# A change to a kernel

A Trainium2 kernel in raw Bass. Each change is traced through the code before it is run; then its result is given, and at the end why.

## The inputs

From the reference program:

~~~python
D_MODEL = 1024
BATCH = 1
SEQ = 1024
DEPTH = 2
HEAD_DIM = 64
Q_HEADS = 8
KV_HEADS = 2
GROUP = Q_HEADS // KV_HEADS
ATTN_WIDTH = Q_HEADS * HEAD_DIM
KV_WIDTH = KV_HEADS * HEAD_DIM
WINDOW = 128
BLOCK = 128
POOL_WIDTH = D_MODEL - ATTN_WIDTH
POOL_WINDOWS = (2, 4, 8, 16)
POOL_GROUPS = len(POOL_WINDOWS)
POOL_GC = POOL_WIDTH // POOL_GROUPS
EVEN_IN = ATTN_WIDTH + 2 * KV_WIDTH + ATTN_WIDTH + POOL_WIDTH + POOL_WIDTH
EVEN_MIX = ATTN_WIDTH + POOL_WIDTH
CONV_WIDTH = D_MODEL
CONV_K = 31
ODD_IN = 3 * CONV_WIDTH
EPS = 1e-6
NEG = -1e30
N_EVEN = (DEPTH + 1) // 2
N_ODD = DEPTH // 2
DEPTH_2 = 1
N_META = 16
D_MIX = D_MODEL
D_ATTN = D_MIX // 2
N_ATTN_HEADS = D_ATTN // HEAD_DIM
D_CONV = D_MIX - D_ATTN
N_CONV_GROUPS = D_CONV // HEAD_DIM
CONV_WIDTH_2 = 3
D_FF = 4 * D_MODEL
Q_BLOCK = 128
EPS_2 = 1e-5
NEG_INF = -1e30
D_IN_PROJ = 3 * D_ATTN + N_ATTN_HEADS + 3 * D_CONV
_drawn_inputs = setup_inputs
def setup_inputs(seed=0):
    out = dict(first_inputs(seed))
    for name, value in second_inputs(seed + 1).items():
        if name != "x":
            out[name + "_2"] = value
    return out
def setup_inputs(seed=0):
    import zlib
    import numpy as np
    out = dict(_drawn_inputs(seed))
    spreads = {}
    factors = {'a_sinks': 3.003,
     'c_ln_b': 3.596,
     'norm_mix_g_2': 3.249,
     'out_norm_g_2': 40.784,
     'norm_mlp_g_2': 12.432,
     'final_norm_g_2': 19.163}
    for name, (base, spread) in spreads.items():
        noise = np.random.default_rng([zlib.crc32(name.encode()), seed]).standard_normal(out[name].shape)
        drawn = base * np.exp(spread * noise) if base else spread * noise
        out[name] = __import__('jax').numpy.asarray(drawn.astype(out[name].dtype))
    for name, factor in factors.items():
        out[name] = (out[name] * factor).astype(out[name].dtype)
    return out
~~~

## The kernel

This version passes the check below. Parts that the changes do not touch are left out, as marked.

~~~python
from contextlib import ExitStack
import concourse.bass as bass
from concourse import mybir
ALU = mybir.AluOpType
ACT = mybir.ActivationFunctionType
AX = mybir.AxisListType
F32 = mybir.dt.float32
F32R = mybir.dt.float32r
BF16 = mybir.dt.bfloat16
I32 = mybir.dt.int32
P = 128
S = 1024
D = 1024
KD = D // P
NB = S // P
HALF = 512
HD = 64
HEADS = 8
GROUP = 4
META = 16
# ... lines 21 to 28 left out
QK_SCALE = HD ** -0.5
# ... lines 30 to 34 left out
C_OUT2 = C_IN2 + 25
C_MLP = C_OUT2 + KD
# ... lines 37 to 46 left out
WORDER = list(range(C_IN0, C_OUT0))
# ... lines 48 to 69 left out
P_REST = len(WORDER)
# ... lines 71 to 73 left out
WORDER += list(range(C_OUT2, C_MLP))
# ... lines 75 to 90 left out
USE = {C_IN0 + n: USE0 + n for n in range(18)}
USE.update({c: USE0 + 18 + n for n, c in enumerate(REST)})
USE.update({C_OUT2 + n: USE0 + 18 + len(REST) + n for n in range(KD)})
USE_MLP = USE0 + 18 + len(REST) + KD
X_IN0, X_OUT0, X_IN1, X_OUT1, X_IN2, X_MLP = 0, (8, 16), (24, 32), (40, 56), (48, 64), 72
# ... lines 96 to 114 left out
def pieces(lo, hi):
    while lo < hi:
        end = min(hi, (lo // HALF + 1) * HALF)
        yield lo, end
        lo = end
def build(nc, x, meta, weights, gains, taps, pool_w, pool_scale, conv_w, b_f, sinks, final_g, out):
    with ExitStack() as ctx:
# ... lines 122 to 132 left out
        X = fixed("X", [P, KD, S])
# ... lines 134 to 163 left out
        SMALL = fixed("SMALL", [P, 96])
        area = top[0]
        assert area + 75904 <= nc.sbuf_usable_end, (area, nc.sbuf_usable_end)
        XTOK = at("XTOK", [P, NB, D], area)
# ... lines 168 to 172 left out
        VT0 = at("VT0", [P, NB, P], o_xh)
        BIAS = at("BIAS", [P, HEADS, 2 * P], o_xh + 4096)
        YT0 = at("YT0", [P, 2, GROUP * HD], o_xh + 12288)
# ... lines 176 to 189 left out
        QL2 = at("QL2", [P, 4, S], area + 33536, F32R)
# ... lines 191 to 195 left out
        QH2 = at("QH2", [P, S], area + 49920, F32R)
# ... lines 197 to 203 left out
        QQ = [at(f"QQ{e}", [P, S], o_s[e] + 4608, F32R) for e in range(2)]
        QM = [at(f"QM{e}", [P, S], o_s[e] + 8704, F32R) for e in range(2)]
        VX = at("VX", [P, NB + 1, 4, 3 * HD], o_x)
        SQ2 = [at(f"SQ2_{n}", [P, HALF], o_xh + 43008 + 2048 * n) for n in range(2)]
        PT2 = [at(f"PT2_{n}", [P, HALF], o) for n, o in enumerate((o_xh + 47104, o_rb, o_rb + 2048))]
        HN = at("HN", [P, 2, HD], o_dist + 512)
# ... lines 210 to 224 left out
        def bank(b, n=1):
            return PS[:, b * HALF:(b + n) * HALF]
        def sem(name):
            return ctx.enter_context(nc.semaphore(name))
        x_in = [sem(f"x_in{b}") for b in range(NB)]
# ... lines 230 to 237 left out
        psum_full = sem("psum_full")
# ... lines 239 to 248 left out
        step = Signal(sem("vector_step"))
# ... lines 250 to 299 left out
        cum_hi = sem("cum_hi")
        cum_lo = sem("cum_lo")
        cum_kept = sem("cum_kept")
        ext_init = sem("ext_init")
        vx_init = sem("vx_init")
        kq_hi = sem("kq_hi")
        kq_lo = sem("kq_lo")
        ext_in = [sem("ext_in0"), sem("ext_in1")]
        slot_in = [sem("slot_in0"), sem("slot_in1")]
        mrow_in = [sem("mrow_in0"), sem("mrow_in1")]
        m2_full = sem("m2_full")
        m2_part = sem("m2_part")
# ... lines 312 to 339 left out
        UNITS0 = 2 * NB
        PAIRS = HEADS // 2
# ... lines 342 to 344 left out
        def unit2(n):
            h, r = divmod(n, PER_HEAD)
# ... lines 347 to 358 left out
        for c in range(1, PAIRS):
            for t in range(2 * NB):
                MAXES[2 * PER_HEAD * (c - 1) + 8 + t + t // NB] = (2 * c + t // NB, t % NB)
        TURNS = {2 * PER_HEAD * (c - 1) + n: 2 * c + e for c in range(1, PAIRS) for e, n in ((0, 16), (1, 25))}
        W_DONE = [(psum_full, USE0 + c + 1) for c in range(P_OUT0[0])]
        n = 0
        for p in range(P_OUT0[0], P_REST):
# ... lines 366 to 372 left out
        for uses in [1] * (P_MLP - P_REST) + kinds:
            n += uses
            W_DONE.append((psum_full, n))
        def tokens(h):
            return slice(h * HALF, (h + 1) * HALF)
        def conv_out(h):
            return slice(0, HALF) if h == 0 else slice(TAPS - 1 + HALF, TAPS - 1 + S)
# ... lines 380 to 382 left out
            return bank(JOB[job] % 4)
        def wait_full(eng, job):
            eng.wait_ge(half_full, JOB[job] + 1)
        def wait_freed(eng, job):
            n = JOB[job]
            eng.wait_ge(bank_free[n % 4], n // 4 + 1)
        def freed_by(ins, job):
            ins.then_inc(bank_free[JOB[job] % 4], 1)
# ... lines 391 to 399 stand in the diff
                sp.dma_start(XTOK[:, b, :], x[b * P:(b + 1) * P, :]).then_inc(x_in[b], 16)
            def load(p):
                u = p % NW
                if p >= NW:
                    sp.wait_ge(*W_DONE[p - NW])
                sp.dma_start(WRAW[:, u, :], weights[WORDER[p]]).then_inc(w_in[u], 16)
            def keep_x():
                sp.wait_ge(x_split, X_IN2[1] + KD)
                sp.dma_start(XD[:, 0:4, :], X[:, 0:4, :]).then_inc(x_kept, 16)
                sp.dma_start(XD[:, 4:8, :], X[:, 4:8, :]).then_inc(x_kept, 16)
            def keep_cum():
                sp.wait_ge(cum_hi, 1)
                sp.dma_start(CUMD[:, 0, :], CUMH[:].bitcast(F32)).then_inc(cum_kept, 16)
                sp.wait_ge(cum_lo, 1)
                sp.dma_start(CUMD[:, 1, :], CUML[:].bitcast(F32)).then_inc(cum_kept, 16)
# ... lines 415 to 421 stand in the diff
                    sp.wait_ge(s2_full, 2 * PER_HEAD * (c - 1))
                for e in range(2):
                    own, first = slice(HD * e, HD * (e + 1)), HD * (1 - e)
                    sp.dma_start(KE[r][e][own, 0:L].bitcast(F32), KH2[own, :].bitcast(F32)).then_inc(ext_in[r], 16)
                    sp.dma_start(QE[r][e][own, :].bitcast(F32), QH2[own, :].bitcast(F32)).then_inc(ext_in[r], 16)
                    sp.dma_start(KE[r][e][first:first + 2, 0:L].bitcast(F32), CUMD[2 * c + e]).then_inc(ext_in[r], 16)
# ... lines 428 to 448 stand in the diff
                sp.wait_ge(m2_lo, h + 1)
                sp.dma_start(QM[e][first + 1:first + 2, :].bitcast(F32).rearrange("p (a b) -> p a b", a=NB), MXL[:].bitcast(F32))\
                    .then_inc(mrow_in[e], 16)
            for p in range(P_IN2B + 6):
                load(p)
            keep_x()
            for p in range(P_IN2B + 6, P_REST + 10):
                load(p)
            keep_cum()
            for p in range(P_REST + 10, P_OUT2):
                load(p)
            extended(0)
# ... lines 461 to 471 stand in the diff
            sp.dma_start(X[:, 4:8, :], XD[:, 4:8, :]).then_inc(x_back, 16)
            for p in range(P_OUT2 + 3, P_END):
                load(p)
            sp.wait_ge(psum_full, USE_MLP + 4 + 12 * (NG - 1))
            sp.dma_start(GFIN[:], final_g).then_inc(gfin_in, 16)
            for b in range(NB):
                sp.wait_ge(o_ready, b + 1)
                sp.dma_start(out[b * P:(b + 1) * P, :], OT[:, b % 2, :]).then_inc(stored[b % 2], 16)
            for n in range(2):
                sp.wait_ge(stored[n], 16 * (NB // 2))
        @block.gpsimd
        def _(pool):
# ... lines 484 to 499 left out
            const(g.memset(GROUPS[0:HD, 0:HD], 1.0))
            const(g.memset(GROUPS[HD:P, HD:P], 1.0))
# ... lines 502 to 527 left out
            def ones_and_zeros(t, e):
                first = HD * (1 - e)
                t = t[first:first + HD, :]
# ... lines 531 to 533 left out
            def init_extended(r):
                for e in range(2):
                    first = HD * (1 - e)
                    init(g.memset(KE[r][e][:, L:LP].bitcast(F32), 0.0))
                    init(g.memset(KE[r][e][first:first + HD, :].bitcast(F32), 1.0))
                    init(ones_and_zeros(QE[r][e], e))
            def init_slot(e):
                init(g.memset(KK[e][:, L:LP].bitcast(F32), 0.0))
                init(ones_and_zeros(QM[e], e))
            def initialized(n):
                g.memset(SMALL[:, 95:96], 0.0).then_inc(ext_init, 1)
                pool.wait_ge(ext_init, n)
# ... lines 546 to 558 left out
            for p in range(P_END):
# ... lines 560 to 562 left out
                for b in BUILT.get(p, ()):
                    diagonals(b)
                if p == P_REST + 5:
                    pool.wait_ge(x_kept, 32)
                    g.memset(VX[:, :, :, HD:2 * HD], 1.0).then_inc(vx_init, 1)
                    pool.wait_ge(vx_init, 1)
                    for n in range(2):
                        own = slice(HD * n, HD * (n + 1))
                        other = slice(HD * (1 - n), HD * (2 - n))
                        init(g.memset(HN[own, n, :], 1.0 / HD))
                        init(g.memset(HN[other, n, :], EPS_B / HD))
                if p == P_REST + 9:
                    pool.wait_ge(cum_kept, 32)
                    init_extended(0)
                    initialized(1)
                if p == P_OUT2 + 1:
# ... lines 579 to 587 stand in the diff
        def _(pe):
            full = Signal(psum_full)
            def transposes_in():
                pe.wait_ge(consts, 2)
                for k in range(KD):
                    if k >= 2:
                        pe.wait_ge(evacuated, k - 1)
                    for b in range(NB):
                        if k == 0:
                            pe.wait_ge(x_in[b], 16)
                        last = nc.tensor.transpose(slot(k)[:, b * P:(b + 1) * P],
                                                   XTOK[:, b, k * P:(k + 1) * P], IDENT[:])
                    full.by(last)
            def three(dst, wh, wl, xh, xl, first, last, cols=None):
                for n, (w, v) in enumerate(((wh, xh), (wh, xl), (wl, xh))):
                    for a, b in cols or ((0, HALF), (HALF, S)):
# ... lines 604 to 615 stand in the diff
                        three(bank(4 + c % 2)[:, 0:MA], *w, XHM[:, k, 0:MA], XLM[:, k, 0:MA], k == 0, k == KD - 1,
                              ((0, MA),))
                        m = three(slot(use), *w, XH[:, k, :], XL[:, k, :], k == 0, k == KD - 1,
                                  ((MA - META, HALF), (HALF, S)))
                    else:
                        m = three(slot(use), *w, XH[:, k, :], XL[:, k, :], k == 0, k == KD - 1)
                m.then_inc(psum_full, 1)
            def half_job(p, job, x_ready=None, hooks=()):
# ... lines 624 to 628 left out
                for k in range(KD):
                    for at_k, hook in hooks:
                        if at_k == k:
                            hook()
                    if x_ready is not None:
                        pe.wait_ge(x_split, x_ready + k + 1)
# ... lines 635 to 637 left out
            def front_job(p, job, before, x_ready=None, hooks=()):
# ... lines 639 to 644 left out
                for k in range(KD):
                    for at_k, hook in hooks:
                        if at_k == k:
                            hook()
                    if x_ready is not None:
                        pe.wait_ge(x_split, x_ready + k + 1)
# ... lines 651 to 654 left out
            def norm(n):
                pe.wait_ge(consts, 7)
                pe.wait_ge(sq_added, (KD - 1) * (n + 1))
                for b in range(NB):
                    m = nc.tensor.matmul(bank(6)[0:8, 0:P], COLSEL[:, 7 - b:15 - b], SSUM[:, b * P:(b + 1) * P],
                                         start=b == 0, stop=b == NB - 1)
                m.then_inc(n_sum, 1)
                pe.wait_ge(n_inv, n + 1)
                for b in range(NB):
# ... lines 664 to 678 left out
            def block0():
                pe.wait_ge(evacuated, USE0 + V0 + 1)
                for b in range(NB):
# ... lines 682 to 695 left out
                def scores(t):
                    n, half = divmod(t, 2)
                    r = half * HD
# ... lines 699 to 701 left out
                    for j in range(GROUP):
                        m = nc.tensor.matmul(slot(t)[:, j * 2 * P + k0:(j + 1) * 2 * P],
                                             P0[r:r + HD, Q0 + j, n * P:(n + 1) * P],
                                             P0[r:r + HD, K0, (n - 1) * P + k0:(n + 1) * P],
# ... lines 706 to 717 left out
                def values(t):
                    n, half = divmod(t, 2)
# ... lines 720 to 723 left out
                    for j in range(GROUP):
                        for h in range(first, 2):
                            m = nc.tensor.matmul(bank(6)[:, j * HD:(j + 1) * HD], PT0[:, 2 * j + h, :],
                                                 VT0[:, n - 1 + h, half * HD:(half + 1) * HD],
# ... lines 728 to 758 left out
            def run_taps(b):
                n, part = divmod(b, 6)
                c, h = TAP_GROUPS[n]
                if part == 0:
                    pe.wait_ge(x_split, (X_IN1[1], X_IN2[0])[h] + KD)
# ... lines 764 to 779 left out
            def out0():
# ... lines 781 to 783 left out
                for k in range(KD):
                    hooks = {0: ((4, lambda: half_sum(0, H_POST0)),), 4: ((5, lambda: half_sum(0, H_PRE1)),)}.get(k, ())
                    half_job(P_OUT0[1] + k, (OUT0, k, 1), X_OUT0[1] if k == 0 else None, hooks)
# ... lines 787 to 790 left out
            def in1():
                for i in range(2 * KD):
                    hooks = {0: ((4, lambda: half_sum(1, H_POST0)),),
                             4: ((5, lambda: half_sum(1, H_PRE1)),)}.get(i, ())
                    half_job(P_IN1A + i, ((N_B, N_A)[i % 2], GLU_ORDER[i // 2], 0), X_IN1[0] if i == 0 else None, hooks)
# ... lines 796 to 808 left out
                for i in range(6):
                    hooks = ((2, lambda: half_sum(0, H_LN)),) if i == 2 else ()
                    half_job(P_IN1C + i, ((N_B, N_A)[i % 2], GLU_ORDER[5 + i // 2], 1), None, hooks)
                    if i == 2:
                        half_wide(0, H_LN)
            def out1_in2():
                for k in range(KD):
                    half_job(P_OUT1A + k, (OUT1, k, 0), X_OUT1[0] if k == 0 else None)
                for k in range(KD):
                    hooks = {0: ((6, lambda: half_sum(0, H_POST1)),), 1: ((2, lambda: half_wide(0, H_POST1)),),
                             4: ((1, lambda: half_sum(0, H_MIX)),), 5: ((1, lambda: half_wide(0, H_MIX)),)}.get(k, ())
                    half_job(P_GATEB + k, (N_G, k, 1), None, hooks)
# ... lines 821 to 824 left out
                for c in range(8):
                    front_job(P_IN2A + c, (IN2, c, 0), (IN2, c - 2, 0) if c >= 2 else None,
                              X_IN2[0] if c == 0 else None)
# ... lines 828 to 832 left out
                for c in range(4):
                    hooks = ((4, lambda: half_sum(1, H_POST1)),) if c == 0 else ()
                    front_job(P_KA + c, (IN2, 17 + c, 0), (IN2, 6 + c if c < 2 else 15 + c, 0), None, hooks)
# ... lines 836 to 838 left out
                half_wide(1, H_MIX)
                for i, c in enumerate((*range(8), *range(17, 21))):
                    half_job(P_IN2B + i, (IN2, c, 1), X_IN2[1] if i == 0 else None)
            def max_tile(h, i):
                r, e = (h // 2) % 2, h % 2
                q = QE[r][e][:, i * P:(i + 1) * P]
                hi = META + P * (i + 1)
                if i == 0:
# ... lines 847 to 853 stand in the diff
                    m = nc.tensor.matmul(dst, q, KE[r][e][:, a:b], start=True, stop=True)
                    if b > hi - P:
                        x = max(a, hi - P)
                        m = nc.tensor.matmul(dst[:, x - a:b - a], IDENTB[:], MASKB[:, x - (hi - P):b - (hi - P)],
# ... lines 858 to 864 stand in the diff
            def max_turn(h):
                pe.wait_ge(m2_neg, h + 1)
                nc.tensor.transpose(bank(6)[0:NB, 0:P], SMALL[:, 32:40], IDENT[:]).then_inc(m2_turned, 1)
            def value_turn(n):
                c, g = divmod(n, 3)
                b = 6 + n % 2
                if g == 0:
                    pe.wait_ge(evacuated, USE[C_IN2 + I_V + c] + 1)
                    pe.wait_ge(yc_root, min(c + 3, 4))
                if n >= 2:
                    pe.wait_ge(v2_taken, n - 1)
                for j in range(4 * g, min(4 * g + 4, NB + 1)):
                    w = min(P, L - j * P)
                    m = nc.tensor.transpose(bank(b)[0:w, (j % 4) * P:(j % 4 + 1) * P], VF[c % 2][:, j * P:j * P + w],
                                            IDENT[:])
                m.then_inc(v2_turned, 1)
            def scores(n):
                h, half, tiles, width, first, last = unit2(n)
                r, e = (h // 2) % 2, h % 2
                if n == 0:
                    pe.wait_ge(evacuated, USE[C_OUT2])
                if n % PER_HEAD == 0:
                    pe.wait_ge(slot_in[e], 80 * (h // 2 + 1))
# ... lines 888 to 890 left out
                for j, q0, a, w in tiles:
                    dst = bank((0, 1, 5)[n % 3])[:, a:a + w]
                    keys = slice(P * j, P * (j + 1))
                    nc.tensor.matmul(dst, KK[e][:, keys], QQ[e][:, q0:q0 + w], start=True, stop=False)
                    m = nc.tensor.matmul(dst, KE[r][e][:, keys], QM[e][:, q0:q0 + w], start=False, stop=True)
# ... lines 896 to 901 left out
            def values(n):
                h, half, tiles, width, first, last = unit2(n)
                c, e = divmod(h, 2)
# ... lines 905 to 911 left out
                for j, q0, a, w in tiles:
                    keys = min(P, L - P * j)
                    m = nc.tensor.matmul(o[:, q0 - half * HALF:q0 - half * HALF + w],
                                         VX[0:keys, j, c, HD * e:HD * e + P], PT2[n % 3][0:keys, a:a + w],
# ... lines 916 to 918 left out
            def head_norm(m_):
                h, half = divmod(m_, 2)
                own = slice(HD * (h % 2), HD * (h % 2 + 1))
# ... lines 922 to 924 left out
                nc.tensor.matmul(bank(4)[own, :], HN[:, h % 2, :], SQ2[m_ % 2][:], start=True,
                                 stop=True).then_inc(hn_sum, 1)
            def attention2():
                scores(0)
                ended = {half_end(m_): m_ for m_ in range(2 * HEADS)}
                for n in range(NU):
                    if n + 1 < NU:
                        scores(n + 1)
                    if n in MAXES:
                        max_tile(*MAXES[n])
                    if n in TURNS:
                        max_turn(TURNS[n])
# ... lines 937 to 952 left out
            def out2(n, ks):
                p = P_OUT2 + n
                u, use = p % NW, USE[C_OUT2 + n]
# ... lines 956 to 968 left out
                if ks[-1] == ORDER2[-1]:
                    m.then_inc(psum_full, 1)
            def mlp():
                def first_kind(c, use, g):
                    for j in range(FG):
# ... lines 974 to 982 left out
                        m.then_inc(psum_full, 1)
                def second_kind(c, use, g):
                    gp = g % 2
                    for j in range(FG):
                        cc = c + j
                        pe.wait_ge(w_ready, cc + 1)
                        for e in range(2):
# ... lines 990 to 996 left out
                            m.then_inc(psum_full, 1)
# ... lines 998 to 1006 left out
            def turn_out(use):
                for b in range(NB):
# ... lines 1009 to 1011 left out
                    for k in range(KD):
                        m = nc.tensor.transpose(slot(use + b)[:, k * P:(k + 1) * P], X[:, k, b * P:(b + 1) * P], IDENT[:])
                    m.then_inc(o_turned, 1)
            transposes_in()
            for c in range(18):
                if c == 2:
                    norm(N_PRE0)
                chunk(c, X_IN0)
# ... lines 1020 to 1023 left out
            for n in range(4):
                for b in ((0, 1), (2, 3), (), ())[n]:
                    wait_freed(pe, JOBS[len(JOBS) - 4 + (b - len(JOBS)) % 4])
                chunk(P_REST + n, X_IN2[1])
            heads_conv(0)
            chunk(P_REST + 4, X_IN2[1], True)
            heads_conv(1)
            for n in range(4):
                chunk(P_REST + 5 + n, X_IN2[1], True)
                if n == 0:
                    heads_conv(2)
                else:
                    for t in range(3):
# ... lines 1037 to 1053 stand in the diff
                out2(n, ORDER2[:-1])
            for n in range(2):
                out2(n, ORDER2[-1:])
            for n in range(2, KD):
                out2(n, ORDER2)
            turn_out(mlp())
        @block.scalar
        def _(act):
# ... lines 1062 to 1066 left out
            def hi(k, src, gain):
# ... lines 1068 to 1091 left out
            for k in range(KD):
                act.wait_ge(evacuated, k + 1)
                hi(k, X[:, k, :], G_PRE0)
            for k in range(KD):
                square(N_PRE0, k, X[:, k, :])
# ... lines 1097 to 1101 left out
            for t in range(UNITS0 + 1):
                if t < UNITS0:
                    act.wait_ge(s0_max, t + 1)
                    k0 = P if t < 2 else 0
                    for j in range(GROUP):
                        s = SS0[:, t % 2, j, k0:2 * P]
                        nc.scalar.activation(s, s, ACT.Exp, bias=SMALL[:, 8 * (t % 2) + j:8 * (t % 2) + j + 1],
                                             accum_out=SMALL[:, 16 + 4 * (t % 4) + j:17 + 4 * (t % 4) + j])
                    sk = SMALL[:, 32 + 4 * (t % 4):36 + 4 * (t % 4)]
# ... lines 1111 to 1121 left out
            for h in range(2):
                for k in range(KD):
                    if h == 0 and k == 0:
                        act.wait_ge(ya_ready, UNITS0)
                        act.dma_start(TAPW[:], taps).then_inc(taps_in, 16)
                        act.dma_start(XMT, meta).then_inc(meta_in, 16)
# ... lines 1128 to 1133 left out
            def new_squares(h, e, ks):
                for k in ks:
                    act.wait_ge(h_new[h], KD * (e == H_MIX) + k + 1)
                    half_square(h, e, k, X[:, k, tokens(h)])
# ... lines 1138 to 1147 left out
            for k in range(KD):
                half_out(0, OUT0, H_POST0, k)
                if k == 1:
                    act.wait_ge(meta_in, 16)
                    act.wait_ge(astep.sem, astep.by(nc.scalar.activation(XMT, XMT, ACT.Square,
                                                                        accum_out=SMALL[0:META, 72:73])))
                    act.dma_start(XMT, meta).then_inc(meta_in, 16)
                if k == 3:
                    nc.scalar.activation(SMALL[0:META, 73:74], SMALL[0:META, 72:73], ACT.Sqrt, scale=1.0 / D,
# ... lines 1157 to 1274 left out
            for c in range(4):
                act.wait_ge(evacuated, USE[C_IN2 + I_B + c] + 1)
                nc.scalar.activation(Q2[:, c, :], CU[:, c, META:], ACT.Square).then_inc(yc_sq, 1)
            def value_taken(n):
                c, g = divmod(n, 3)
# ... lines 1280 to 1285 left out
                else:
                    out = VX[0:META, NB, c, :].rearrange("p (b d) -> p b d", b=3)[:, 0:3:2, :]
                    src = bank(6 + n % 2)[0:META, 0:P].rearrange("p (b d) -> p b d", b=2)
                nc.scalar.activation(out, src, ACT.Copy).then_inc(v2_taken, 1)
            for c in range(4):
                act.wait_ge(yc_sum, c + 1)
                nc.scalar.activation(Q2[:, c, :], bank(6, 2), ACT.Sqrt, scale=1.0 / HD,
# ... lines 1293 to 1296 left out
                if c == 1:
                    act.wait_ge(evacuated, USE[C_IN2 + I_F] + 1)
                    z, e = T2[0][0:8, :], T2[1][0:8, :]
                    for f, s, b in ((ACT.Abs, 1.0, 0.0), (ACT.Exp, -1.0, 0.0), (ACT.Ln, 1.0, 1.0)):
                        ins = nc.scalar.activation(e, z if f == ACT.Abs else e, f, scale=s, bias=b)
                        if f == ACT.Ln:
                            ins.then_inc(f_log, 1)
                        else:
                            act.wait_ge(astep.sem, astep.by(ins))
                    act.wait_ge(z_ready, 1)
# ... lines 1307 to 1313 stand in the diff
                        act.wait_ge(slot_in[e], 80 * c)
# ... lines 1315 to 1320 stand in the diff
            def max_hi(h):
                act.wait_ge(m2_turned, h + 1)
                if h >= 1:
                    act.wait_ge(mrow_in[(h - 1) % 2], 32 * ((h - 1) // 2 + 1))
                nc.scalar.activation(MXH[:], bank(6)[0:NB, 0:P], ACT.Copy).then_inc(m2_hi, 1)
            def weights_of(n):
                h, half, tiles, width, first, last = unit2(n)
                act.wait_ge(s2_full, n + 1)
# ... lines 1329 to 1335 left out
                    act.wait_ge(hn_sum, m - 1)
                nc.scalar.activation(SQ2[m % 2][:], bank(2 + m % 2), ACT.Square).then_inc(o2_sq, 1)
            def roots(c):
                act.wait_ge(hn_kept, 4 * (c + 1))
                nc.scalar.activation(K2[:, c, 0:S], K2[:, c, 0:S], ACT.Sqrt).then_inc(hn_root, 1)
            def heads_hi(c):
                act.wait_ge(y2_ready, c + 1)
                nc.scalar.activation(YH[:, c, 0:S], Q2[:, c, :], ACT.Copy).then_inc(y2_hi, 1)
# ... lines 1344 to 1352 stand in the diff
                weights_of(n)
# ... lines 1354 to 1361 stand in the diff
                    heads_hi(c - 1)
                if 5 <= n < 9:
                    conv_hi(n - 5)
                if n in TURNS:
                    max_hi(TURNS[n])
            squares(2 * HEADS - 1)
            roots(PAIRS - 1)
            heads_hi(PAIRS - 1)
            act.wait_ge(evacuated, USE_MLP)
            for k in range(KD):
                hi(k, X[:, k, :], G_MLP)
            for k in range(KD):
                square(N_MLP, k, X[:, k, :])
# ... lines 1375 to 1387 left out
            for b in range(NB):
# ... lines 1389 to 1391 left out
                r = SMALL[:, 76 + b % 2:77 + b % 2]
                ins = nc.scalar.activation(OSQ[:], slot(USE_MLP + 3 * NG * FG + b), ACT.Square, accum_out=r)
                act.wait_ge(astep.sem, astep.by(ins))
                nc.scalar.activation(SMALL[:, 78 + b % 2:79 + b % 2], r, ACT.Sqrt, scale=1.0 / D,
# ... lines 1396 to 1398 left out
        def _(dve):
            def then(ins):
                dve.wait_ge(step.sem, step.by(ins))
            def lo(x_ready, k, src, gain):
                dve.wait_ge(x_hi, x_ready + k + 1)
                v.scalar_tensor_tensor(out=XL[:, k, :], in0=src, scalar=GAINS[:, gain, k:k + 1], in1=XH[:, k, :].bitcast(F32),
                                       op0=ALU.mult, op1=ALU.subtract).then_inc(x_split, 1)
            def half_lo(h, x_ready, k, src):
                dve.wait_ge(x_hi, x_ready[h] + k + 1)
# ... lines 1408 to 1433 left out
            def take(c, dst):
                use = USE[c]
                dve.wait_ge(psum_full, use + 1)
                v.tensor_copy(dst, slot(use)).then_inc(evacuated, 1)
                dve.wait_ge(evacuated, use + 1)
            for k in range(KD):
                dve.wait_ge(psum_full, k + 1)
                v.tensor_copy(X[:, k, :], slot(k)).then_inc(evacuated, 1)
                if k >= 1:
                    lo(X_IN0, k - 1, X[:, k - 1, :], G_PRE0)
            lo(X_IN0, KD - 1, X[:, KD - 1, :], G_PRE0)
# ... lines 1445 to 1447 left out
            with dve.Fori(0, U0 // 2 + 2) as i:
                for u in range(2):
                    use = USE0 + u
                    dve.wait_ge(psum_full, i * 2 + (use + 1))
# ... lines 1452 to 1470 left out
            for c in range(4):
                windows(c)
                dve.wait_ge(psum_full, USE0 + GB0 + c + 1)
                v.tensor_tensor(P0[:, GB0 + c, :], slot(USE0 + GB0 + c), RB[:], ALU.mult).then_inc(evacuated, 1)
            for c in range(4):
                dve.wait_ge(psum_full, USE0 + GA0 + c + 1)
# ... lines 1477 to 1489 left out
            def maxima0(t):
                n, half = divmod(t, 2)
# ... lines 1492 to 1497 left out
                mx = SMALL[:, 48:52]
                for j in range(GROUP):
                    ins = v.tensor_tensor_reduce(SS0[:, t % 2, j, k0:], slot(t)[:, j * 2 * P + k0:(j + 1) * 2 * P],
                                                 BIAS[:, half * GROUP + j, k0:], QK_SCALE, -3e38, ALU.add, ALU.max,
                                                 SMALL[:, 48 + j:49 + j])
# ... lines 1503 to 1505 left out
                then(v.tensor_scalar(SMALL[:, 8 * (t % 2):8 * (t % 2) + 4], mx, -1.0, None, ALU.mult))
                v.tensor_tensor(SMALL[:, 32 + 4 * (t % 4):36 + 4 * (t % 4)], sinks_, mx,
                                ALU.subtract).then_inc(s0_max, 1)
            def output0(t):
                n, half = divmod(t, 2)
# ... lines 1511 to 1513 left out
                den = SMALL[:, 52:56]
                then(v.tensor_tensor(den, SMALL[:, 16 + 4 * (t % 4):20 + 4 * (t % 4)],
                                     SMALL[:, 32 + 4 * (t % 4):36 + 4 * (t % 4)], ALU.add))
                then(v.reciprocal(SMALL[:, 56:60], den))
# ... lines 1518 to 1520 left out
                for j in range(GROUP):
                    ins = v.tensor_scalar(YT0[:, t % 2, j * HD:(j + 1) * HD], bank(6)[:, j * HD:(j + 1) * HD],
                                          SMALL[:, 56 + j:57 + j], None, ALU.mult)
                ins.then_inc(yt0_ready, 1)
            def gate0(t):
                n, half = divmod(t, 2)
# ... lines 1527 to 1544 left out
            def add_output(h, stage, e, gain, ks):
                for k in ks:
# ... lines 1547 to 1549 left out
                    y, x_ = YG[:, k, tokens(h)], X[:, k, tokens(h)]
# ... lines 1551 to 1558 left out
            def scaled_lo(h, e, x_ready, gain, ks):
                n = KD * (e == H_MIX)
                for k in ks:
# ... lines 1562 to 1564 left out
                    if k < KD:
                        if k >= 2:
                            dve.wait_ge(x_split, x_ready[h] + k - 1)
                        v.scalar_tensor_tensor(out=bank(SCALED_BANKS[h, e][k % 2]), in0=X[:, k, tokens(h)],
                                               scalar=GAINS[:, gain, k:k + 1], in1=bank(4 + h), op0=ALU.mult,
                                               op1=ALU.mult).then_inc(h_scaled[h], 1)
                    if k >= 1:
                        half_lo(h, x_ready, k - 1, bank(SCALED_BANKS[h, e][(k - 1) % 2]))
# ... lines 1573 to 1578 left out
            def conv(h, g, first=0, end=TAPS):
                acc = bank(7)
                for i in range(first, end):
# ... lines 1582 to 1587 left out
                    elif i < TAPS - 1:
# ... lines 1589 to 1623 left out
            for k in range(1, KD):
                half_add(0, H_POST0, k)
                if k == 4:
                    dve.wait_ge(m_root, 1)
                    dve.wait_ge(meta_in, 32)
                    r = SMALL[0:META, 74:75]
                    then(v.reciprocal(r, SMALL[0:META, 73:74]))
# ... lines 1631 to 1701 left out
            scaled_lo(0, H_MIX, X_IN2, G_MIX, range(KD + 1))
# ... lines 1703 to 1729 left out
            scaled_lo(1, H_MIX, X_IN2, G_MIX, range(KD + 1))
            def take_long(c, dst, add=None):
                use, rows = USE[c], dst.shape[0]
                dve.wait_ge(psum_full, use + 1)
# ... lines 1734 to 1746 left out
            for c in range(4):
# ... lines 1748 to 1754 left out
                use = USE[C_IN2 + I_B + c]
                dve.wait_ge(psum_full, use + 1)
# ... lines 1757 to 1766 left out
            heads_conv(0)
            dve.wait_ge(f_log, 1)
            z, e = T2[0][0:8, :], T2[1][0:8, :]
            then(v.scalar_tensor_tensor(out=z, in0=z, scalar=0.0, in1=e, op0=ALU.min, op1=ALU.subtract))
            then(v.tensor_tensor_scan(e, z, z, 0.0, ALU.add, ALU.min))
            z_done = v.tensor_scalar(z, e, -1.0 / QK_SCALE, None, ALU.mult)
            z_done.then_inc(z_ready, 1)
            dve.wait_ge(cum_hi, 1)
            v.tensor_tensor(CUML[:], z, CUMH[:].bitcast(F32), ALU.subtract).then_inc(cum_lo, 1)
# ... lines 1776 to 1790 stand in the diff
                dve.wait_ge(m2_full, NB * h + i + 1)
                w = min(META + P * (i + 1), S)
                if i == 0:
# ... lines 1794 to 1800 stand in the diff
                    v.tensor_scalar(SMALL[:, 32:40], SMALL[:, 20:28], -1.0, None, ALU.mult).then_inc(m2_neg, 1)
            def max_lo(h):
                dve.wait_ge(m2_hi, h + 1)
                if h >= 1:
                    dve.wait_ge(mrow_in[(h - 1) % 2], 32 * ((h - 1) // 2 + 1))
                v.tensor_tensor(MXL[:], bank(6)[0:NB, 0:P], MXH[:].bitcast(F32), ALU.subtract).then_inc(m2_lo, 1)
# ... lines 1807 to 1819 stand in the diff
                c, e = divmod(h, 2)
                own = slice(HD * e, HD * (e + 1))
                dve.wait_ge(o2_sq, m + 1)
                dve.wait_ge(slot_in[0], 80 * (c + 1))
                dve.wait_ge(slot_in[1], 80 * (c + 1))
                v.tensor_copy(Q2[own, c, half * HALF:(half + 1) * HALF], bank(2 + m % 2)[own, :]).then_inc(o2_taken, 1)
            def norms(m):
                h, half = divmod(m, 2)
                c, e = divmod(h, 2)
                own = slice(HD * e, HD * (e + 1))
                dve.wait_ge(hn_sum, m + 1)
                v.tensor_copy(K2[own, c, half * HALF:(half + 1) * HALF], bank(4)[own, :]).then_inc(hn_kept, 1)
            def inverse(c, q):
                dve.wait_ge(hn_root, c + 1)
                s = slice(q * 2 * P, (q + 1) * 2 * P)
# ... lines 1835 to 1843 left out
            def conv_lo(c):
                dve.wait_ge(cv_hi, c + 1)
                v.tensor_tensor(CVL[:, c, META:], CU[:, c, META:], CVH[:, c, :].bitcast(F32),
                                ALU.subtract).then_inc(cv_split, 1)
            ended = {half_end(m) + 1: m for m in range(2 * HEADS)}
            for n in range(NU):
                if n in ended:
                    output2(ended[n])
# ... lines 1852 to 1859 stand in the diff
                    scaled(c - 1)
                if s == 12 and c >= 1:
                    heads_lo(c - 1)
                if 6 <= n < 10:
                    conv_lo(n - 6)
                if n in MAXES:
# ... lines 1866 to 1871 stand in the diff
                    norms(m)
            for q in range(4):
                inverse(PAIRS - 1, q)
            scaled(PAIRS - 1)
            heads_lo(PAIRS - 1)
            for k in range(KD):
                use = USE[C_OUT2 + k]
                dve.wait_ge(psum_full, use + 1)
                if k == 0:
                    dve.wait_ge(x_back, 32)
                v.tensor_tensor(X[:, k, :], X[:, k, :], slot(use), ALU.add).then_inc(evacuated, 1)
            for k in range(KD):
                lo(X_MLP, k, X[:, k, :], G_MLP)
# ... lines 1885 to 1887 left out
            def hidden(g, use, i=None):
# ... lines 1889 to 1893 left out
                for j in range(FG):
                    if g > 0 or j >= 2:
                        dve.wait_ge(a_split, n_c + (FG * g + j - 1))
                    dve.wait_ge(psum_full, n_u + (use + j + 1))
# ... lines 1898 to 1902 left out
            def add_out(use, i=None):
                n_u = 0 if i is None else i * 24
                for e in range(KD):
                    dve.wait_ge(psum_full, n_u + (use + e + 1))
                    v.tensor_tensor(X[:, e, :], X[:, e, :], slot(use + e), ALU.add).then_inc(evacuated, 1)
# ... lines 1908 to 1918 left out
            for b in range(NB):
                dve.wait_ge(o_root, b + 1)
                r = SMALL[:, 80:81]
                if b >= 1:
                    dve.wait_ge(o_ready, b)
                then(v.reciprocal(r, SMALL[:, 78 + b % 2:79 + b % 2]))
# ... lines 1925 to 1933 left out
def kernel(**inputs):
# ... lines 1935 to 1939 left out
    q = w[:, 0:512].reshape(D, 2, GROUP, HD).transpose(0, 2, 1, 3).reshape(D, 512)
# ... lines 1941 to 1959 left out
    arrays = {
        "x": a["x"][0],
        "meta": a["meta_tokens_2"],
# ... lines 1963 to 1981 left out
~~~

## The check

Each version is built for the chip and then run in the instruction-level simulator with its race detector on. The run must end, and the outputs must be finite and agree with the reference within bounds. A version can fail by a data race, a semaphore race, a deadlock, NaN or inf, wrong values, a read of memory that it has not written, or a refusal by the build. The simulator fills memory that was never written with NaN and refuses most reads of bytes that still belong to an earlier tile.

## Change 1, to the kernel above

~~~diff
--- before.py
+++ after.py
@@ -391,9 +391,18 @@
         def diagonal(b, n):
             n += 6 * (b % 2)
             return SQH[:, 1, n // 4, (n % 4) * P:(n % 4 + 1) * P] if n < 8 else RBM[:, HALF + (n - 8) * P:HALF + (n - 7) * P]
+        def max_bank(h, i):
+            return 4 if h < 2 and i % 2 == 1 else 6
         def beyond(c):
             i = c if c < 8 else c - 9
             return bank((6, 4)[i % 2])[:, 0:LB]
+        def slot_queries(eng, h):
+            c, e = divmod(h, 2)
+            own, other = slice(HD * e, HD * (e + 1)), slice(HD * (1 - e), HD * (2 - e))
+            eng.wait_ge(kq_lo, 2 * c + 2)
+            eng.dma_start(QQ[e][own, :].bitcast(F32), QH2[own, :].bitcast(F32)).then_inc(slot_in[e], 16)
+            eng.dma_start(QQ[e][other, :].bitcast(F32), QH2[own, :].bitcast(F32)).then_inc(slot_in[e], 16)
+            eng.dma_start(QM[e][own, :].bitcast(F32), QL2[own, c, :].bitcast(F32)).then_inc(slot_in[e], 16)
         @block.sync
         def _(sp):
             for b in range(NB):
@@ -415,7 +424,7 @@
                 sp.wait_ge(cum_kept, 32)
             def extended(c):
                 r = c % 2
-                sp.wait_ge(ext_init, 1 if r == 0 else 3)
+                sp.wait_ge(ext_init, 1 if r == 0 else 4)
                 sp.wait_ge(cum_kept, 32)
                 sp.wait_ge(kq_hi, 2 * c + 2)
                 if c >= 2:
@@ -428,21 +437,22 @@
             def slots(h):
                 c, e = divmod(h, 2)
                 own, other = slice(HD * e, HD * (e + 1)), slice(HD * (1 - e), HD * (2 - e))
-                sp.wait_ge(ext_init, 2 if e == 0 else 4)
-                sp.wait_ge(kq_hi, 2 * c + 2)
                 sp.wait_ge(kq_lo, 2 * c + 2)
                 if c >= 1:
                     sp.wait_ge(s2_full, PER_HEAD * (h - 1))
+                else:
+                    sp.wait_ge(psum_full, USE[C_OUT2])
                 sp.dma_start(KK[e][own, 0:L].bitcast(F32), KH2[own, :].bitcast(F32)).then_inc(slot_in[e], 16)
                 sp.dma_start(KK[e][other, 0:L].bitcast(F32), KL2[own, c, :].bitcast(F32)).then_inc(slot_in[e], 16)
-                sp.dma_start(QQ[e][own, :].bitcast(F32), QH2[own, :].bitcast(F32)).then_inc(slot_in[e], 16)
-                sp.dma_start(QQ[e][other, :].bitcast(F32), QH2[own, :].bitcast(F32)).then_inc(slot_in[e], 16)
-                sp.dma_start(QM[e][own, :].bitcast(F32), QL2[own, c, :].bitcast(F32)).then_inc(slot_in[e], 16)
+                if h >= 1:
+                    slot_queries(sp, h)
             def max_rows(h):
                 e = h % 2
                 first = HD * (1 - e) + 2
                 if h >= 2:
                     sp.wait_ge(s2_full, PER_HEAD * (h - 1))
+                else:
+                    sp.wait_ge(ext_init, 2 + h)
                 sp.wait_ge(m2_hi, h + 1)
                 sp.dma_start(QM[e][first:first + 1, :].bitcast(F32).rearrange("p (a b) -> p a b", a=NB), MXH[:].bitcast(F32))\
                     .then_inc(mrow_in[e], 16)
@@ -461,11 +471,11 @@
             for p in range(P_OUT2, P_OUT2 + 3):
                 load(p)
             for c in range(PAIRS):
-                if c >= 1:
-                    extended(c)
                 slots(2 * c)
                 max_rows(2 * c)
                 slots(2 * c + 1)
+                if c + 1 < PAIRS:
+                    extended(c + 1)
                 max_rows(2 * c + 1)
             sp.wait_ge(pv_done, NU)
             sp.dma_start(X[:, 0:4, :], XD[:, 0:4, :]).then_inc(x_back, 16)
@@ -579,9 +589,9 @@
                     pool.wait_ge(psum_full, USE[C_OUT2])
                     init_slot(0)
                     initialized(2)
+                    init_slot(1)
+                    initialized(3)
                     init_extended(1)
-                    initialized(3)
-                    init_slot(1)
                     initialized(4)
             low(P_END - 1)
         @block.tensor
@@ -604,12 +614,14 @@
                         m = nc.tensor.matmul(dst[:, a:b], w, v[:, a:b], start=first and n == 0,
                                              stop=last and n == 2)
                 return m
-            def chunk(p, x_ready, meta=False):
+            def chunk(p, x_ready, meta=False, hooks=None):
                 c = WORDER[p]
                 u, use = p % NW, USE[c]
                 pe.wait_ge(w_ready, p + 1)
                 pe.wait_ge(evacuated, use - 1)
                 for k in range(KD):
+                    for hook in (hooks or {}).get(k, ()):
+                        hook()
                     pe.wait_ge(x_split, x_ready + k + 1)
                     w = (WH[:, u, k * P:(k + 1) * P], WL[:, u, k * P:(k + 1) * P])
                     if meta:
@@ -847,7 +859,9 @@
                     pe.wait_ge(ext_in[r], 96 * (h // 4 + 1))
                     if h == 0:
                         pe.wait_ge(v2_taken, 12)
-                pe.wait_ge(m2_part, NB * h + i)
+                behind = 2 if h < 2 else 1
+                if NB * h + i >= behind:
+                    pe.wait_ge(m2_part, NB * h + i + 1 - behind)
                 if i == 0 and h >= 1:
                     pe.wait_ge(m2_lo, h)
                 def masked(q, dst, a, b, hi):
@@ -858,7 +872,7 @@
                                              start=False, stop=True, skip_group_check=True)
                     return m
                 for a, b in pieces(0, min(hi, S)):
-                    m = masked(q, bank(6, 2)[:, a:b], a, b, hi)
+                    m = masked(q, bank(max_bank(h, i), 2)[:, a:b], a, b, hi)
                 if i == 0:
                     m = masked(QE[r][e][:, S - P:S], bank(6)[:, hi:hi + META], S, L, L)
                 m.then_inc(m2_full, 1)
@@ -1037,17 +1051,17 @@
                         value_turn(3 * (n - 1) + t)
                 if n == 1:
                     heads_conv(3)
-            for n in range(4):
-                chunk(P_REST + 9 + n, X_IN2[1])
-                if n == 0:
-                    for t in range(9, 12):
-                        value_turn(t)
-                if 1 <= n <= 2:
-                    for i in range(4 * n - 4, 4 * n):
-                        max_tile(0, i)
-            max_turn(0)
-            for i in range(NB):
-                max_tile(1, i)
+            def tile(h, i):
+                return lambda: max_tile(h, i)
+            chunk(P_REST + 9, X_IN2[1])
+            for t in range(9, 12):
+                value_turn(t)
+            chunk(P_REST + 10, X_IN2[1])
+            chunk(P_REST + 11, X_IN2[1], hooks={k: (tile(0, k),) for k in range(KD)})
+            chunk(P_REST + 12, X_IN2[1], hooks={1: (lambda: max_turn(0),), 3: (tile(1, 0),), 4: (tile(1, 1), tile(1, 2)),
+                                                5: (tile(1, 3),), 6: (tile(1, 4),), 7: (tile(1, 5),)})
+            max_tile(1, 6)
+            max_tile(1, 7)
             max_turn(1)
             attention2()
             for n in range(2):
@@ -1307,7 +1321,7 @@
                     nc.scalar.activation(CUMH[:], z, ACT.Copy).then_inc(cum_hi, 1)
             for n in range(3, 12):
                 value_taken(n)
-            def keys_queries_hi(c):
+            def keys_hi(c):
                 if c >= 1:
                     act.wait_ge(ext_in[(c - 1) % 2], 96 * ((c - 1) // 2 + 1))
                     for e in range(2):
@@ -1315,6 +1329,7 @@
                 else:
                     wait_freed(act, (IN2, 20, 1))
                 nc.scalar.activation(KH2[:], K2[:, c, :], ACT.Copy).then_inc(kq_hi, 1)
+            def queries_hi(c):
                 if c == 0:
                     act.wait_ge(evacuated, USE[C_IN2 + I_Q] + 1)
                 nc.scalar.activation(QH2[:], Q2[:, c, :], ACT.Copy).then_inc(kq_hi, 1)
@@ -1344,9 +1359,12 @@
             def conv_hi(c):
                 act.wait_ge(yc_ready, c + 1)
                 nc.scalar.activation(CVH[:, c, :], CU[:, c, META:], ACT.Copy).then_inc(cv_hi, 1)
-            keys_queries_hi(0)
+            keys_hi(0)
+            queries_hi(0)
+            max_hi(0)
+            act.wait_ge(psum_full, USE[C_OUT2])
+            slot_queries(act, 0)
             act.wait_ge(evacuated, USE[C_OUT2])
-            max_hi(0)
             max_hi(1)
             ended = {half_end(m) + 1: m for m in range(2 * HEADS)}
             for n in range(NU):
@@ -1354,8 +1372,10 @@
                 if n in ended:
                     squares(ended[n])
                 c, s = divmod(n, 2 * PER_HEAD)
-                if s == 2 and c + 1 < PAIRS:
-                    keys_queries_hi(c + 1)
+                if s == 3 and c + 1 < PAIRS:
+                    keys_hi(c + 1)
+                if s == 4 and c + 1 < PAIRS:
+                    queries_hi(c + 1)
                 if s == 5 and c >= 1:
                     roots(c - 1)
                 if s == 11 and c >= 1:
@@ -1776,15 +1796,18 @@
             for c in range(4):
                 w = C_IN2 + I_V + c
                 if c == 0:
+                    dve.wait_ge(cum_lo, 1)
+                elif c == 1:
                     dve.wait_ge(cum_kept, 32)
                 elif c >= 2:
                     dve.wait_ge(v2_turned, 3 * (c - 1))
                 take_long(w, VF[c % 2][:])
                 if c < 3:
                     heads_conv(c + 1)
-            def keys_queries_lo(c):
+            def keys_lo(c):
                 dve.wait_ge(kq_hi, 2 * c + 1)
                 v.tensor_tensor(KL2[:, c, :], K2[:, c, :], KH2[:].bitcast(F32), ALU.subtract).then_inc(kq_lo, 1)
+            def queries_lo(c):
                 dve.wait_ge(kq_hi, 2 * c + 2)
                 v.tensor_tensor(QL2[:, c, :], Q2[:, c, :], QH2[:].bitcast(F32), ALU.subtract).then_inc(kq_lo, 1)
             def max_part(h, i):
@@ -1794,7 +1817,7 @@
                     if h >= 1:
                         dve.wait_ge(m2_turned, h)
                     then(v.tensor_reduce(SMALL[:, 28:29], bank(6)[:, w:w + META], AX.X, ALU.max))
-                v.tensor_reduce(SMALL[:, 20 + i:21 + i], bank(6, 2)[:, 0:w], AX.X, ALU.max).then_inc(m2_part, 1)
+                v.tensor_reduce(SMALL[:, 20 + i:21 + i], bank(max_bank(h, i), 2)[:, 0:w], AX.X, ALU.max).then_inc(m2_part, 1)
                 if i == NB - 1:
                     dve.wait_ge(m2_part, NB * (h + 1))
                     then(v.tensor_tensor(SMALL[:, 27:28], SMALL[:, 27:28], SMALL[:, 28:29], ALU.max))
@@ -1807,13 +1830,17 @@
             for c in range(4):
                 take(C_IN2 + I_Q + c, Q2[:, c, :])
                 if c == 0:
-                    keys_queries_lo(0)
-                if 1 <= c <= 2:
-                    for i in range(4 * c - 4, 4 * c):
+                    keys_lo(0)
+                    queries_lo(0)
+                if c == 1:
+                    for i in range(NB):
                         max_part(0, i)
-            max_lo(0)
-            for i in range(NB):
-                max_part(1, i)
+                if c == 2:
+                    max_lo(0)
+                    for i in range(6):
+                        max_part(1, i)
+            max_part(1, 6)
+            max_part(1, 7)
             max_lo(1)
             def output2(m):
                 h, half = divmod(m, 2)
@@ -1852,8 +1879,6 @@
                 if n - 2 in ended:
                     norms(ended[n - 2])
                 c, s = divmod(n, 2 * PER_HEAD)
-                if s == 3 and c + 1 < PAIRS:
-                    keys_queries_lo(c + 1)
                 if 6 <= s < 10 and c >= 1:
                     inverse(c - 1, s - 6)
                 if s == 10 and c >= 1:
@@ -1866,6 +1891,10 @@
                     max_part(*MAXES[n])
                 if n in TURNS:
                     max_lo(TURNS[n])
+                if s == 4 and c + 1 < PAIRS:
+                    keys_lo(c + 1)
+                if s == 5 and c + 1 < PAIRS:
+                    queries_lo(c + 1)
             output2(2 * HEADS - 1)
             for m in range(2 * HEADS):
                 if half_end(m) + 3 >= NU:
~~~

### Trace

1. Hunks in order.
 - Helpers: `max_bank` (banks 4-5 for odd i of heads 0 and 1, else 6-7); `slot_queries` (three DMAs, 48 on `slot_in[e]`).
 - SP: `extended(1)` waits `ext_init` 4. `slots` loses the `ext_init` and `kq_hi` waits and gains `psum_full`. `max_rows` gains `ext_init` 2+h. `extended(c+1)` moves ahead of `max_rows(2c+1)`.
 - Pool: `init_slot(1)` goes before `init_extended(1)`.
 - PE: hooks in `chunk`; `behind` of 2; max tiles moved into the last two Q chunks.
 - ACT: keys and queries split (s=3, s=4); `max_hi(0)` moved ahead of the `evacuated` wait; the slot 0 queries issued by ACT.
 - DVE: `cum_lo` for VF[0] and `cum_kept` for VF[1]; keys and queries split (s=4, s=5); max parts reordered around the Q takes.

2. Bank reuse by the tiles. Index n = 8h+i waits `m2_part` >= n-1 for n >= 2, so tile n-2, the last of the same parity, has been read. Tile 2 (bank 6) waits 1; tile 3 (bank 4) waits 2; tile 9 waits 8; tile 15 waits 14. NB is even, so parity carries from head 0 to head 1. Tile (2,0) has behind=1 and waits 16, all of heads 0 and 1.
 The tail `bank(6)[:, hi:hi+META]` is for i=0 only, where `max_bank` is 6, and DVE reads it from bank 6. Writer and reader agree.

3. Does `max_turn(0)` in bank 6 clash with a tile? It waits `m2_neg` 1, after all eight parts. `tile(1,0)` then waits `m2_lo` 1, and DVE's `max_lo(0)` waited for ACT's `m2_hi` 1. Both readers of the turned rows are done, closed by `pe.wait_ge(m2_lo, h)`.

4. Other users of banks 4 and 5. Before: the V chunks' meta columns in `bank(4 + c % 2)`. Tile (0,0) waits `v2_taken` 12, value turn 9 waits `evacuated` of V3, and Q chunks pass no meta. `take_long`'s body is left out, but its `evacuated` count already guards reuse of those banks.
 After: `scores(2)` takes bank 5, and `head_norm` bank 4. PE first passes `max_turn(1)`, which waits `m2_neg` 2, after part 16. That closes it.
 The open accumulation of the Q chunk sits in `slot(use)`. The Trainium skill's PSUM page makes `first_mm` clear only the bank it writes, so tiles in banks 4 to 7 leave that sum alone. Max tiles in banks 4 to 7 stay clear of `slot(use)` because the chunk's slots alternate below bank 4, as the `evacuated >= use - 1` wait and the layout of the other banks indicate.

5. Can PE, DVE and ACT lock over the Q chunks?
 - Q2 chunk: needs Q0 taken. Tiles 0 and 1 need no part, tile 2 needs part 1; DVE runs parts 0-7 after taking Q1, whose chunk is finished. Tile 7 waits part 6.
 - Q3 chunk: needs Q1 taken. At k=1 `max_turn(0)` needs the eighth part, present before DVE takes Q2. ACT runs `max_hi(0)` before its `psum_full` wait, so `m2_hi` comes. DVE takes Q2, runs `max_lo(0)`, and k=3 proceeds. Tile (1,2) waits part 9, tile (1,5) part 12.
 - DVE runs parts (1,0) to (1,5), all of whose tiles are issued inside Q3, then takes Q3. Tiles (1,6) and (1,7) wait 13 and 14. `max_turn(1)` waits the last part.
 - `tile(0,0)` needs `extended(0)`: `kq_hi` 2 comes from ACT after Q0 is evacuated, and SP has already issued the loads through P_OUT2-1.
 - `max_lo(1)` needs `mrow_in[0]` 32: SP's `slots(0)` needs `psum_full` at USE[C_OUT2] (Q3's chunk), and `ext_init` 2 needs the same. No cycle.

6. Slot 0 without the `ext_init` wait. `init_slot(0)` writes `KK[0][:, L:LP]` and half `first` of QM[0], which is the other half; the DMAs write `KK[..., 0:L]`, QQ and the own half of QM. They are disjoint. The maximum rows do land in the memset half, and `max_rows` waits 2 for h=0 and 3 for h=1, matching the new pool order 2=slot 0, 3=slot 1, 4=extended 1.
 PE reads the memset columns at j=8. Its path to `ext_init` is now through `mrow_in`. The start of `scores` after `slot_in` is left out (888-890); the maximum rows themselves need an `mrow_in` wait there.
 Earlier contents of the slot area: ACT waits `psum_full` USE[C_OUT2], the very wait the pool used.

7. Semaphore counts on `slot_in[0]`: SP 32 plus ACT 48 is 80, so a wait for 80 needs every increment. Could `slots(2)` add before ACT's wait in `keys_hi(1)`? `slots(2)` needs `kq_lo` 4, which follows `keys_hi(1)` and `queries_hi(1)`. Closed.
 `kq_lo` 2c+2 implies `kq_hi` 2c+2, because `queries_lo` waits for it; the dropped wait was redundant.

8. Does `extended(c+1)` ahead of `max_rows(2c+1)` lock? `extended(1)` waits `kq_hi` 4, from ACT at n=4, which depends on `scores` of head 0 only: slots(0) and max_rows(0), both issued earlier. ACT at n=3 waits `slot_in[1]` 80, issued by `slots(1)` before `extended(1)`. `max_rows(1)` is needed only at n=PER_HEAD. Tile (2,0) at n=8 then needs `ext_in[1]` 96, available after n=4.
 Middle trip c=1: `extended(2)` waits `s2_full` 2*PER_HEAD and `kq_hi` 6 (s=4 of pair 1). Head 2's scores have slots(2) and max_rows(2), and head 3 comes later. Last trip c=2: `extended(3)` waits `s2_full` 4*PER_HEAD, past all uses of KE[1] by heads 2 and 3. c=3 has none.

9. KH2 and QH2 overwritten: `keys_hi(c)` waits `ext_in` of c-1 and 80*c on both slots; `queries_hi(c)` follows on ACT. DVE's read is covered because the slot DMAs waited `kq_lo`. DVE at s=4 waits for ACT at s=3, and at s=5 for s=4: forward only. `output2` of c overwrites Q2 after both slots' 80*(c+1), so after `queries_lo(c)`.

10. Relaxed memory waits. VF[0] now waits `cum_lo`: ACT's and DVE's reads of z are over, but the DMA out of CUMH and CUML need not be. VF's address is left out, so an overlap with CUMH or CUML cannot be tested; keeping `cum_kept` for VF[1] suggests that VF[0] covers z alone.
 `max_hi(0)` and `max_lo(0)` write MXH and MXL while Q3's chunk still reads XH and XL. These addresses are left out too. The area DMAs still wait for `psum_full`, placed just after `max_hi(0)`, which suits MXH outside the X area. No printed line shows an overlap.

11. Operands: ACT starting DMAs is legal, since the DMA page makes an ACT-issued transfer hardware-generated like SP's. `SMALL[:, 20:29]` is rewritten for head 1 only after `m2_turned` 1.

12. Forecast: every printed ordering closes. The riskiest new access is the odd tiles in banks 4-5 ahead of bank 5's scores, closed by `m2_neg` in `max_turn(1)`. The residue is the unseen addresses of VF[0], MXH and MXL, where a data race would be the first failure. A pass is expected.

Verdict before the run: it passes the check (chance of passing: 75 in 100).

### Result

The version passed the check. It also gave the right result on a Trainium2 chip.

## Why change 1 passed

A near version failed with a data race:

~~~text
RaceCondition: Single-core race (core 0)
WRITE(VF0_94) without proper synchronization with prior op READ(T2_0_96) which is DVE instruction #1158, but this WRITE is only synchronized with DVE instructions through #1157.
Prior Instruction I-16767 : DVE TensorTensor wait:S[cum_hi]>=1 out=[dt.float32r@CUML_99_set:[[1040, 8], [1, 1040]]] in=[dt.float32@T2_0_96_set:[[1040, 8], [1, 1040]], dt.float32@CUMH_98_set:[[1040, 8], [1, 1040]]] op=AluOpType.subtract  update:S[cum_lo]++1
Current Instruction I-16769 : DVE TensorCopy wait:S[psum_full]>=32 out=[dt.float32@VF0_94_set:[[1040, 128], [1, 264]]] in=[dt.float32@PS_set+2560:[[4096, 128], [1, 264]]]  update:S[vector_step]++1
~~~

From that version to this one:

~~~diff
--- before.py
+++ after.py
@@ -1796,5 +1796,7 @@
             for c in range(4):
                 w = C_IN2 + I_V + c
-                if c == 1:
+                if c == 0:
+                    dve.wait_ge(cum_lo, 1)
+                elif c == 1:
                     dve.wait_ge(cum_kept, 32)
                 elif c >= 2:
~~~

The place that could break most easily is the first write of `VF[0]`. The old code held it with `dve.wait_ge(cum_kept, 32)` at c == 0; the change moves that wait to c == 1. The message shows that VF0 overlaps T2_0, whose first eight rows are `z`. `z` is read on DVE itself by the subtract into `CUML`, which increments `cum_lo`.

The near version had no wait on the readers of `z` at c == 0, only the `psum_full` wait that the message shows. Its message names that pair: the TensorTensor reading T2_0_96 and the TensorCopy writing VF0_94, with the write "only synchronized with DVE instructions through #1157". Both run on DVE, so issue order alone did not satisfy the checker. The added `if c == 0: dve.wait_ge(cum_lo, 1)` waits for that very subtract. ACT's read of `z` is covered earlier, since the subtract itself waits `cum_hi` 1. In the kernel before the change, `cum_kept` 32 covered all this, because SP's second copy waits `cum_lo`.

The rule is the message's: a reuse of bytes by a compute instruction needs a wait or an explicit drain that covers the earlier reader's completion, on the same engine too. The order of the maximum tiles also holds: `m2_part` frees each bank before its next tile, and `scores` in bank 5 follows `max_turn(1)`.

The trace in hindsight. The forecast was right. Step 10 decided it: it picked out the relaxed wait and said that over `z` "ACT's and DVE's reads of z are over", which is what `cum_lo` 1 gives. It guessed the overlap of VF[0] with `z`, as the addresses are left out; the near version's message confirms it. The pass settles its doubts about CUMH, CUML, MXH and MXL for the checker, and the chip run gave the right result.

Step 4 placed `slot(use)` below bank 4 by inference, which rests on left-out lines. Step 6 also left the start of `scores` unread.

To carry over. When a change weakens a wait ahead of a write into reused bytes, list every earlier reader of those bytes, the writing engine's own included, and check that the remaining wait covers each one's completion.
